# A change to a kernel

A Trainium2 kernel in Tile for eight cores. Each change is traced through the code before it is run; then its result is given, and at the end why.

## The inputs

From the reference program:

~~~python
D_MODEL = 2048
BATCH = 1
SEQ = 256
DEPTH = 1
HEAD_DIM = 128
SB_HEADS = 6
SB_BLOCK = 128
DIL_GROUPS = ((128, 1), (512, 4), (2048, 16))
DIL_HEADS_PER_GROUP = 2
DIL_HEADS = DIL_HEADS_PER_GROUP * len(DIL_GROUPS)
GLA_HEADS = 4
GLA_DK = 128
GLA_DV = 256
GLA_GATE_RANK = 16
GLA_GATE_TAU = 16.0
GLA_CHUNK = 64
N_BRANCH = 3
D_FF = -(-8 * D_MODEL // (3 * 256)) * 256
N_MOD = 6
EPS = 1e-6
SB_W = SB_HEADS * HEAD_DIM
DIL_W = DIL_HEADS * HEAD_DIM
DIL_OUT_W = DIL_HEADS_PER_GROUP * HEAD_DIM
GLA_QK_W = GLA_HEADS * GLA_DK
GLA_V_W = GLA_HEADS * GLA_DV
IN_SPLITS = (SB_W, SB_W, SB_W, DIL_W, DIL_W, DIL_W, GLA_QK_W, GLA_QK_W, GLA_V_W, GLA_V_W, GLA_GATE_RANK, N_BRANCH * D_MODEL)
IN_WIDTH = sum(IN_SPLITS)
kernel_name = "hybrid_sb_dilated_gla_adaln_block"
_drawn_inputs = setup_float32
def setup_float32(seed: int = 0) -> dict:
    key = jax.random.key(0)
    ks = jax.random.split(key, 20)
    L, D = DEPTH, D_MODEL
    def normal(k, shape, scale):
        return jax.random.normal(k, shape, jnp.float32) * scale
    return {
        "x": normal(ks[0], (BATCH, SEQ, D), 1.0),
        "c": normal(ks[1], (BATCH, D), 1.0),
        "w_ada": normal(ks[2], (L, D, N_MOD * D), 0.5 * D ** -0.5),
        "b_ada": normal(ks[3], (L, N_MOD * D), 0.02),
        "norm1_gain": 1.0 + normal(ks[4], (L, D), 0.02),
        "norm2_gain": 1.0 + normal(ks[5], (L, D), 0.02),
        "w_in": normal(ks[6], (L, D, IN_WIDTH), D ** -0.5),
        "sb_q_gain": 1.0 + normal(ks[7], (L, HEAD_DIM), 0.02),
        "sb_k_gain": 1.0 + normal(ks[8], (L, HEAD_DIM), 0.02),
        "dil_q_gain": 1.0 + normal(ks[9], (L, HEAD_DIM), 0.02),
        "dil_k_gain": 1.0 + normal(ks[10], (L, HEAD_DIM), 0.02),
        "w_gla_a": normal(ks[11], (L, GLA_GATE_RANK, GLA_QK_W), GLA_GATE_RANK ** -0.5),
        "b_gla_a": normal(ks[12], (L, GLA_QK_W), 0.02),
        "gla_out_gain": 1.0 + normal(ks[13], (L, GLA_DV), 0.02),
        "w_br_sb": normal(ks[14], (L, SB_W, D), SB_W ** -0.5),
        "w_br_dil": normal(ks[15], (L, DIL_OUT_W, D), DIL_OUT_W ** -0.5),
        "w_br_gla": normal(ks[16], (L, GLA_V_W, D), GLA_V_W ** -0.5),
        "w_out": normal(ks[17], (L, D, D), D ** -0.5),
        "w_ffn_in": normal(ks[18], (L, D, 2 * D_FF), D ** -0.5),
        "w_ffn_out": normal(ks[19], (L, D_FF, D), D_FF ** -0.5),
    }
def setup_float32(seed=0):
    import zlib
    import numpy as np
    out = dict(_drawn_inputs(seed))
    spreads = {}
    factors = {'norm1_gain': 8.0,
     'norm2_gain': 8.0,
     'sb_q_gain': 28.673,
     'sb_k_gain': 30.827,
     'dil_q_gain': 8.0,
     'dil_k_gain': 8.0,
     'w_gla_a': 2.965,
     'b_gla_a': 41.957,
     'gla_out_gain': 8.0}
    for name, (base, spread) in spreads.items():
        noise = np.random.default_rng([zlib.crc32(name.encode()), seed]).standard_normal(out[name].shape)
        drawn = base * np.exp(spread * noise) if base else spread * noise
        out[name] = __import__('jax').numpy.asarray(drawn.astype(out[name].dtype))
    for name, factor in factors.items():
        out[name] = (out[name] * factor).astype(out[name].dtype)
    return out
def setup_inputs():
    return {k: jnp.asarray(v).astype(jnp.bfloat16) for k, v in setup_float32(0).items()}
~~~

## The kernel

This version passes the check below. Parts that the changes do not touch are left out, as marked.

~~~python
from contextlib import ExitStack
import concourse.bass as bass
from concourse import mybir
C8 = ("core_a", "core_b", "hbm")
AF = mybir.ActivationFunctionType
ALU = mybir.AluOpType
AX = mybir.AxisListType
bf = mybir.dt.bfloat16
f32 = mybir.dt.float32
i32 = mybir.dt.int32
EPS = 1e-6
G = [list(range(8))]
DF = 5632
DFC = 704
GATE0 = 7696
def input_shard_spec():
    return {
        "w_br_sb": (None, None, C8),
        "w_br_dil": (None, None, C8),
        "w_br_gla": (None, None, C8),
        "w_out": (None, None, C8),
        "w_ffn_out": (None, C8, None),
        "norm2_gain": (None, C8),
    }
def kernel(tc, ins, outs):
    nc = tc.nc
    out = outs[0]
    V, S, P, T, SP = nc.vector, nc.scalar, nc.gpsimd, nc.tensor, nc.sync
    x = ins["x"][0]
    w_ada = ins["w_ada"][0]
    w_in = ins["w_in"][0]
    w_fi = ins["w_ffn_in"][0]
    w_fo = ins["w_ffn_out"][0]
    with tc.sbuf_pool(name="w", bufs=1) as wp, tc.sbuf_pool(name="s", bufs=1) as sp, \
# ... lines 35 to 38 left out
        def ps():
            cnt[0] += 1
            if pps[0] is not None and cnt[0] % 2:
                return pps[0].tile([128, 512], f32, name="pb")
            return pp.tile([128, 512], f32, name="ps")
        cur = [sp]
        tps = []
        class _TP:
            def tile(self, *a, **k):
                return tps[-1].tile(*a, **k)
# ... lines 49 to 51 left out
        def st(shape, name, dt=f32):
            return cur[-1].tile(shape, dt, name=name)
        ada_t = [wp.tile([128, 16, 256], bf, name=f"ada{i}") for i in range(4)]
        AW = wp.tile([128, 16, 1152], bf, name="AW")
        GW = wp.tile([128, 3, 16, 256], bf, name="GW")
        BR = wp.tile([128, 16, 256], bf, name="BR")
        WO = wp.tile([128, 16, 256], bf, name="WO")
        FI = wp.tile([128, 16, 1408], bf, name="FI")
        hist = []
        depth = [0]
        def ld(o, i, after=None):
            d = SP.dma_start(out=o, in_=i)
            if after is not None:
                tc.add_manual_dep(d.ins, after.ins.name,
                                  mybir.DependencyInfo(mybir.DependencyClass.Sync, mybir.DependencyReason.DATA))
            hist.append(d.ins)
            if depth[0] and len(hist) > depth[0]:
                tc.add_manual_dep(d.ins, hist[-1 - depth[0]].name,
                                  mybir.DependencyInfo(mybir.DependencyClass.Sync, mybir.DependencyReason.DATA))
        def kp(ap):
            return ap.rearrange("(k p) n -> p k n", p=128)
        apos = [0]
        def al(shape, dt=f32):
            n = 1
            for d in shape[1:]:
                n *= d
            w = n * (2 if dt == f32 else 1)
            v = FI[:].rearrange("p k n -> p (k n)")[:, 18432 - apos[0] - w:18432 - apos[0]]
            apos[0] += w
            if dt == f32:
                v = v.bitcast(f32)
            if len(shape) == 3:
                v = v.rearrange("p (a b) -> p a b", a=shape[1])
            return v
        cw = xpool.tile([16, 128], bf, name="cw")
        n1w = xpool.tile([16, 128], bf, name="n1w")
        ba = xpool.tile([6, 256], bf, name="ba")
        gw = xpool.tile([5, 128], bf, name="gw")
        ng = xpool.tile([2, 256], bf, name="ng")
        x32 = xpool.tile([128, 512], bf, name="x32")
# ... lines 92 to 94 left out
        S.dma_start(out=cw[:], in_=ins["c"].rearrange("o (k p) -> (o k) p", p=128))
        S.dma_start(out=n1w[:], in_=ins["norm1_gain"].rearrange("o (k p) -> (o k) p", p=128))
        def ldx(e, q):
            e.dma_start(out=xn[:, :, q * 512:(q + 1) * 512],
                        in_=x[:, q * 512:(q + 1) * 512].rearrange("(b p) d -> p b d", p=128))
        S.preload_act_table_set("natural_log_exp_and_others")
        pid = SP.partition_id()
        def load_ada(t, j, parts=2, after=None):
            src = kp(w_ada[:, bass.ds(pid * 256 + j * 2048, 256)])
            n = 16 // parts
            for i in range(parts):
                ld(t[:, i * n:(i + 1) * n, :], src[:, i * n:(i + 1) * n, :], after)
        SP.dma_start(out=x32[:], in_=x[bass.ds(pid * 32, 32), :].rearrange("t (q f) -> (t q) f", q=4))
        SP.dma_start(out=ba[:], in_=ins["b_ada"].rearrange("o (j n) -> (o j) n", j=6)[:, bass.ds(pid * 256, 256)])
        load_ada(ada_t[0], 1)
        m_ss = st([128, 1], "m_ss")
        junk = xpool.tile([128, 512], bf, name="junk")
        i_ss = S.activation(junk[:], x32[:], AF.Square, accum_out=m_ss[:])
        load_ada(ada_t[1], 0, 2, i_ss)
        ldx(SP, 0)
        pid = nc.partition_id()
        hd = pid % 4
        role = (7 - pid) // 4 * 3 + pid // 6 + pid // 7
        ET = mybir.EngineType
        tc.switch_hint({e: role for e in (ET.PE, ET.Activation, ET.DVE, ET.Pool, ET.SP)}, 4, "role")
        def late_loads():
            for i, nm in enumerate(("sb_q_gain", "sb_k_gain", "dil_q_gain", "dil_k_gain")):
                SP.dma_start(out=gw[i:i + 1, :], in_=ins[nm][:, :])
            SP.dma_start(out=ng[0:1, :], in_=ins["norm2_gain"][:, :])
            SP.dma_start(out=ng[1:2, :], in_=ins["gla_out_gain"][:, :])
            SP.dma_start(out=gw[4:5, :], in_=ins["b_gla_a"][:, bass.ds(hd * 128, 128)])
            SP.dma_start(out=wga_b[:], in_=ins["w_gla_a"][0][:, bass.ds(hd * 128, 128)])
            SP.dma_start(out=xs[:], in_=x[:, bass.ds(pid * 256, 256)].rearrange("(b p) d -> p b d", p=128))
        ones_f = st([128, 256], "ones_f")
        V.memset(ones_f[:], 1.0)
# ... lines 130 to 134 left out
        P.affine_select(out=id_f[:], in_=ones_f[:, 0:128], pattern=[[-1, 128]], compare_op=ALU.is_equal,
                        fill=0.0, base=0, channel_multiplier=1)
# ... lines 137 to 139 left out
        P.affine_select(out=sel[:], in_=ones_f[:, 0:32], pattern=[[-4, 32]], compare_op=ALU.is_ge,
                        fill=0.0, base=0, channel_multiplier=1)
        P.affine_select(out=sel[:], in_=sel[:], pattern=[[4, 32]], compare_op=ALU.is_ge,
                        fill=0.0, base=3, channel_multiplier=-1)
        mo = [st([128, 3, 128], f"mo{h}", bf) for h in range(2)]
        for h in range(2):
            P.memset(mo[h][:], 0.0)
        def ptb():
            return ps()[:].bitcast(bf)
# ... lines 149 to 152 left out
        ce = st([128, 16], "ce")
        S.activation(ce[:], cT[:], AF.Exp, scale=-1.0)
        V.tensor_scalar_add(ce[:], ce[:], 1.0)
        V.reciprocal(ce[:], ce[:])
# ... lines 157 to 165 left out
        def ada_mm(t):
            p = ps()
            for m in range(2):
                for k in range(16):
                    T.matmul(p[:, m:m + 1], lhsT=t[:, k, m * 128:(m + 1) * 128], rhs=sc[:, k:k + 1],
                             start=k == 0, stop=k == 15)
            return p
        def bada(j):
            return baT[:, j, :]
        def exchange(name, dst, src, hold=None, **pat):
            if hold is not None:
                tc.hold_ready_signals(G, hold.ins, stream=name)
            with tc.collective(replica_groups=G, shared_outs=[dst], sems=1, stream=name) as cc:
                (recv,) = cc.sems
                inc = cc.remote_dma_broadcast_einops(dst, src, remote_sem=recv, **pat)
                cc.wait_inc(recv, inc, acquire=[dst])
            return cc.last_trigger
        def allgather(name, dst, src, hold=None):
            return exchange(name, dst, src, hold, repeat="R p f -> S p R f")
        def alltoall(name, dst, src, hold=None):
            return exchange(name, dst, src, hold, rearrange="R p S f -> S p R f")
        e_ss = st([128, 8, 1], "e_ss")
        allgather("ss", e_ss[:], m_ss[:])
        m_ada = st([128, 4], "m_ada")
        e_ada = st([128, 8, 4], "e_ada")
        pj = ada_mm(ada_t[0])
        V.tensor_tensor(m_ada[:, 2:4], pj[:, 0:2], bada(1), op=ALU.add)
        smat = xpool.tile([128, 8, 32], f32, name="smat")
        L1 = st([128, 258], "L1")
        invr = xpool.tile([128, 256], f32, name="invr")
# ... lines 196 to 207 left out
        for tb in range(2):
            T.matmul(pS[:, 256 + tb:257 + tb], lhsT=smf[:, tb * 128:(tb + 1) * 128], rhs=ones_f[:, 0:1],
                     start=True, stop=True)
        S.activation(L1[:], pS[:, 0:258], AF.Ln, scale=1.0 / 2048, bias=eps_t[:])
        S.activation(invr[:], L1[:, 0:256], AF.Exp, scale=0.5)
        S.activation(rstd[:], L1[:], AF.Exp, scale=-0.5)
        pj = ada_mm(ada_t[1])
        V.tensor_tensor(m_ada[:, 0:2], pj[:, 0:2], bada(0), op=ALU.add)
        V.tensor_copy(xn[:, 0, 512:514], m_ada[:, 0:2])
        allgather("ada", e_ada[:], m_ada[:])
        def front():
            V.scalar_tensor_tensor(a1[:].rearrange("p (r m) -> p r m", r=8), e_ada[:, :, 2:4], 1.0,
                                   vT[:, 0:16].rearrange("p (r m) -> p r m", r=8), op0=ALU.add, op1=ALU.mult)
            V.tensor_copy(sh1[:].rearrange("p (r m) -> p r m", r=8), e_ada[:, :, 0:2])
        def late_vecs(pv):
            gTw = tp.tile([5, 128], f32, name="gTw")
            V.tensor_copy(gTw[:], gw[:])
            ngw = tp.tile([2, 256], f32, name="ngw")
            V.tensor_copy(ngw[:], ng[:])
            T.transpose(pv[:, 0:5], gTw[:], id_f[0:5, 0:5])
            for m in range(2):
                T.transpose(pv[:, 6 + 2 * m:8 + 2 * m], ngw[:, m * 128:(m + 1) * 128], id_f[0:2, 0:2])
            V.tensor_copy(gT[:], pv[:, 0:5])
            V.tensor_copy(nT[:], pv[:, 6:10].rearrange("p (m w) -> p w m", m=2))
        h = st([128, 16, 256], "h", bf)
        pxs = [None] * 4
        def xtrans(q):
            for kk in range(4):
                k = q * 4 + kk
                for tb in range(2):
                    T.transpose(pxs[q][:, kk * 256 + tb * 128:kk * 256 + (tb + 1) * 128],
                                xn[:, tb, k * 128:(k + 1) * 128], id_b[:])
        def make_h(q):
            for kk in range(4):
                k = q * 4 + kk
                t = tp.tile([128, 256], f32, name="ht")
                S.activation(t[:], invr[:], AF.Copy, scale=sh1[:, k:k + 1])
                V.scalar_tensor_tensor(h[:, k, :], pxs[q][:, kk * 256:(kk + 1) * 256], a1[:, k:k + 1], t[:],
                                       op0=ALU.mult, op1=ALU.add)
        sg = st([128, 3, 2, 256], "sg")
        def load_gates(bs=(0, 1, 2)):
            for b in bs:
                src = kp(w_in[:, bass.ds(pid * 256 + GATE0 + b * 2048, 256)])
                for i in range(2):
                    SP.dma_start(out=GW[:, b, i * 8:(i + 1) * 8, :], in_=src[:, i * 8:(i + 1) * 8, :])
        def gate(b, m):
            p = ps()
            for k in range(16):
                T.matmul(p[:, 0:256], lhsT=GW[:, b, k, m * 128:(m + 1) * 128], rhs=h[:, k, :], start=k == 0, stop=k == 15)
            g = tp.tile([128, 256], f32, name="gt")
            gi = V.tensor_tensor(g[:], p[:, 0:256], nrstd[:], op=ALU.mult)
            V.tensor_scalar_min(g[:], g[:], 43.0)
            S.activation(g[:], g[:], AF.Exp)
            S.activation(g[:], g[:], AF.Ln, bias=1.0)
            S.activation(sg[:, b, m, :], g[:], AF.Exp, scale=-1.0)
            return gi
        def wave(cols, first=False):
            if first:
                xe = ExitStack()
                xtp = xe.enter_context(tc.psum_pool(name="xt", bufs=4))
                for q in range(4):
                    pxs[q] = xtp.tile([128, 1024], bf, name="xt")
                xtrans(0)
                front()
                make_h(0)
                V.tensor_scalar_mul(nrstd[:], rstd[:, 0:256], -1.0)
                V.scalar_tensor_tensor(erow[:], invr[:], EPS, invr[:], op0=ALU.mult, op1=ALU.mult)
            pl = [pp.tile([128, 512], f32, name="ps") for _ in cols]
            for k in range(16):
                if first and k % 4 == 2 and k < 12:
                    xtrans(k // 4 + 1)
                    make_h(k // 4 + 1)
                for p, (lo, w) in zip(pl, cols):
                    T.matmul(p[0:w, 0:256], lhsT=AW[:, k, lo:lo + w], rhs=h[:, k, :], start=k == 0, stop=k == 15)
            if first:
                late_vecs(xtp.tile([128, 1024], bf, name="xt")[:].bitcast(f32))
                xe.close()
            return pl
        def vnat(lo, w, dst):
            for tb in range(2):
                p = ps()
                for k in range(16):
                    T.matmul(p[:, 0:w], lhsT=h[:, k, tb * 128:(tb + 1) * 128], rhs=AW[:, k, lo:lo + w],
                             start=k == 0, stop=k == 15)
                S.activation(dst[:, tb, :], p[:, 0:w], AF.Copy, scale=rstd[:, 256 + tb:257 + tb])
        def load_cols(pieces, cuts, wx=False):
            for n, (lo, hi) in enumerate(zip(cuts[:-1], cuts[1:])):
                for dlo, src in pieces:
                    SP.dma_start(out=AW[:, lo:hi, dlo:dlo + src.shape[1]], in_=kp(src)[:, lo:hi, :])
                if wx and n < 3:
                    ldx(SP, n + 1)
            if wx:
                late_loads()
        def load_attn(c):
            load_cols([(0, c(0, 0, 384)), (384, c(768, 0, 128))], (0, 2, 6, 10, 16), True)
            load_cols([(512, c(768, 128, 256))], (0, 4, 8, 10, 12, 16))
            load_cols([(768, c(1536, 0, 384))], (0, 2, 4, 6, 8, 10, 12, 14, 16))
            load_gates()
        def qk_ss(p):
            sq = tp.tile([128, 256], bf, name="sq")
            S.activation(sq[:], p[:, 0:256], AF.Square)
            p2 = ps2()
            T.matmul(p2[:, 0:256], lhsT=ones_b[:], rhs=sq[:], start=True, stop=False)
            T.matmul(p2[:, 0:256], lhsT=ones_b[:], rhs=erow[:], start=False, stop=True)
            return p2
        def qk_fin(p, p2, gain, qh):
            r = tp.tile([128, 256], f32, name="qkr")
            S.activation(r[:], p2[:, 0:256], AF.Ln, scale=1.0 / 128)
            S.activation(r[:], r[:], AF.Exp, scale=-0.5)
            V.scalar_tensor_tensor(qh, p[:, 0:256], gain, r[:], op0=ALU.mult, op1=ALU.mult)
        def ps2():
            return pps[0].tile([128, 512], f32, name="pb")
        def common_qkv(gcol, mid=None, setup=None):
            qk = al([128, 6, 256])
            pl = wave([(i * 128, 128) for i in range(4)], first=True)
            if setup is not None:
                setup()
            gq = st([128, 2], "gq")
            V.tensor_scalar_mul(gq[:, 0:1], gT[:, gcol:gcol + 1], 128.0 ** -0.5)
            V.tensor_copy(gq[:, 1:2], gT[:, gcol + 1:gcol + 2])
            open_ps(arm_pb)
            vv = st([128, 2, 384], "vv", bf)
            p45 = []
            for i in range(4, 6):
                p = ps2()
                for k in range(16):
                    T.matmul(p[:, 0:256], lhsT=AW[:, k, i * 128:(i + 1) * 128], rhs=h[:, k, :], start=k == 0, stop=k == 15)
                p45.append(p)
                for n in (2 * i - 8, 2 * i - 7):
                    p2 = qk_ss(pl[n])
                    qk_fin(pl[n], p2, gq[:, 1:2] if n >= 3 else gq[:, 0:1], qk[:, n, :])
            pv_ = []
            if mid is not None:
                for tb in range(2):
                    p2 = qk_ss(p45[tb])
                    qk_fin(p45[tb], p2, gq[:, 1:2], qk[:, 4 + tb, :])
                mid(qk)
            for tb in range(2):
                p = pp.tile([128, 512], f32, name="ps")
                for k in range(16):
                    T.matmul(p[:, 0:384], lhsT=h[:, k, tb * 128:(tb + 1) * 128], rhs=AW[:, k, 768:1152],
                             start=k == 0, stop=k == 15)
                if mid is None:
                    p2 = qk_ss(p45[tb])
                    qk_fin(p45[tb], p2, gq[:, 1:2], qk[:, 4 + tb, :])
                S.activation(vv[:, tb, :], p[:, 0:384], AF.Copy, scale=rstd[:, 256 + tb:257 + tb])
            return qk, vv
        def arm_sb():
            i = pid % 2
            def c(base, lo, n):
                return w_in[:, bass.ds(i * 384 + (base + lo), n)]
            load_attn(c)
            mlt = st([128, 128], "mlt")
            P.affine_select(out=mlt[:], in_=ones_f[:, 0:128], pattern=[[1, 128]], compare_op=ALU.is_gt,
# ... lines 362 to 368 left out
            U = st([128, 128], "U", bf)
# ... lines 370 to 373 left out
            def f_z(hh):
# ... lines 375 to 378 left out
                az = tp.tile([128, 384], f32, name="az")
                S.activation(az[:], z[:, 0:384], AF.Abs)
                S.activation(az[:], az[:], AF.Exp, scale=-1.0)
                S.activation(az[:], az[:], AF.Ln, bias=1.0)
                sps = tp.tile([128, 384], f32, name="sps")
                V.scalar_tensor_tensor(sps[:], z[:, 0:384], 0.0, az[:], op0=ALU.max, op1=ALU.add)
                lr = tp.tile([128, 384], bf, name="lr")
                V.tensor_tensor(lr[:], sps[:], nm[:].rearrange("p a b -> p (a b)"), op=ALU.mult)
                lb = tp.tile([128, 384], f32, name="lb")
                V.tensor_tensor(lb[:], z[:, 0:384], sps[:], op=ALU.subtract)
                st8[hh] = [lr, lb]
            def f_a(hh):
# ... lines 391 to 397 left out
                w = tp.tile([128, 384], bf, name="wsb")
                S.activation(w[:], lb[:], AF.Exp)
                wm = w[:].rearrange("p (a b) -> p a b", a=3)[:, 0:3:2, :]
                V.tensor_tensor(wm, wm, mltb[:].unsqueeze(1).to_broadcast([128, 2, 128]), op=ALU.mult)
                st8[hh] = w
            def f_o(hh):
                w = st8[hh]
                o = ps()
                vs = [vv[:, tb, hh * 128:(hh + 1) * 128] for tb in range(2)]
                T.matmul(o[:, 0:128], lhsT=vs[0], rhs=w[:, 0:128], start=True, stop=True)
                T.matmul(o[:, 128:256], lhsT=vs[0], rhs=w[:, 128:256], start=True, stop=False)
                T.matmul(o[:, 128:256], lhsT=vs[1], rhs=w[:, 256:384], start=False, stop=True)
                V.tensor_copy(mo[0][:, hh, :], o[:, 0:128])
                V.tensor_copy(mo[1][:, hh, :], o[:, 128:256])
            f_z(0)
            f_z(1)
            f_z(2)
            gate(0, 0)
            f_a(0)
            f_a(1)
            gate(0, 1)
            f_o(0)
            f_a(2)
            f_o(1)
            gate(1, 0)
            f_o(2)
        def arm_dil(i):
            def c(base, lo, n):
                return w_in[:, base + i * 384 + lo:base + i * 384 + lo + n]
            load_attn(lambda b_, lo, n: c(2304 + b_, lo, n))
            heads = [3 * i + n for n in range(3)]
            bias = al([128, 3, 256])
            PT = st([128, 3, 384], "PT", bf)
            prs = []
            def setup():
                di = st([128, 256], "di", i32)
                P.iota(di[:], pattern=[[-1, 256]], base=128, channel_multiplier=1)
                df = st([128, 256], "df")
                V.tensor_copy(df[:], di[:])
                dm = st([128, 256], "dm", i32)
                dmf = st([128, 256], "dmf")
                for n, hd_ in enumerate(heads):
                    sl = 2.0 ** (-8.0 * (hd_ + 1) / 6.0)
                    g = hd_ // 2
                    if g == 0:
                        V.tensor_scalar(dmf[:], df[:], 128.5, -1e30, op0=ALU.is_gt, op1=ALU.mult)
                    else:
                        V.tensor_single_scalar(dm[:], di[:], 3 if g == 1 else 15, op=ALU.bitwise_and)
                        V.tensor_copy(dmf[:], dm[:])
                        V.tensor_scalar(dmf[:], dmf[:], 0.5, -1e30, op0=ALU.is_gt, op1=ALU.mult)
# ... lines 448 to 450 left out
            ORD = (0, 2, 1)
            pair = i
            def attn(qk):
# ... lines 454 to 456 left out
                for tb in range(2):
                    W = 128 + 128 * tb
# ... lines 459 to 464 left out
                    pr = st([128, 3, W], f"pr{tb}", bf)
                    for q, (lo, hi) in enumerate(((0, 2), (2, 3))):
                        v = lg[:, lo:hi, :].rearrange("p g s -> p (g s)")
                        j = pair if q == 0 else 1 - pair
                        V.reduce_max(nmx[:, tb, j:j + 1], v, axis=AX.X, negate=True)
                        S.activation(v, v, AF.Exp, bias=nmx[:, tb, j:j + 1], accum_out=sm[:, tb, j:j + 1])
                        V.reciprocal(rc[:, tb, j:j + 1], sm[:, tb, j:j + 1])
                        V.tensor_scalar_mul(pr[:, lo:hi, :], lg[:, lo:hi, :], rc[:, tb, j:j + 1])
                    prs.append(pr)
                ls = st([128, 2, 2], "ls")
                S.activation(ls[:], sm[:], AF.Ln)
                V.tensor_tensor(ls[:], ls[:], nmx[:], op=ALU.subtract)
                for tb in range(2):
                    V.tensor_copy(mo[tb][:, 2, 0:2], ls[:, tb, :])
                    V.tensor_tensor(mo[tb][:, 2, 2:4], ls[:, tb, :], mo[tb][:, 2, 0:2], op=ALU.subtract)
                gate(0, 0)
                gate(0, 1)
                gate(1, 0)
            qk, vv = common_qkv(2, attn, setup)
            for tb in range(2):
                pq = ps()[:].bitcast(bf)
                n = 0
                for g in range(3):
                    for sb in range(tb + 1):
                        T.transpose(pq[:, n * 128:(n + 1) * 128], prs[tb][:, g, sb * 128:(sb + 1) * 128], id_b[:])
                        n += 1
                if tb == 0:
                    V.tensor_copy(PT[:, :, 0:128], pq[:, 0:384].rearrange("p (g t) -> p g t", g=3))
                else:
                    V.tensor_copy(PT[:, :, 128:384], pq[:, 0:768].rearrange("p (g t) -> p g t", g=3))
            for q, ns in enumerate(((0, 1), (2,))):
                j = pair if q == 0 else 1 - pair
                o = ps()
                for n in ns:
# ... lines 499 to 503 left out
                    for sb in range(2):
                        T.matmul(o[:, 128:256], lhsT=vv[:, sb, g * 128:(g + 1) * 128],
                                 rhs=PT[:, n, 128 + sb * 128:256 + sb * 128],
                                 start=n == ns[0] and sb == 0, stop=n == ns[-1] and sb == 1)
                for hf in range(2):
                    V.tensor_copy(mo[hf][:, j, :], o[:, hf * 128:hf * 128 + 128])
        def arm_gla():
            def c(base, n):
                return w_in[:, bass.ds(hd * n + base, n)]
            load_cols([(0, c(4608, 128)), (128, c(5120, 128)), (256, c(6656, 256))], (0, 2, 6, 10, 16), True)
            load_cols([(768, w_in[:, 7680:7696])], (0, 16))
            load_cols([(512, c(5632, 256))], (0, 2, 4, 6, 8, 10, 12, 14, 16))
            load_gates()
            LV = (64, 32, 16, 8)
            lq = {b: al([128, 256], bf) for b in LV}
            lk = {b: al([128, 256], bf) for b in LV}
            for b in LV:
                P.memset(lq[b][:], 0.0)
                P.memset(lk[b][:], 0.0)
            it = st([128, 128], "it", i32)
            is_ = st([128, 128], "is", i32)
            P.iota(it[:], pattern=[[1, 128]], base=0, channel_multiplier=0)
            P.iota(is_[:], pattern=[[0, 128]], base=0, channel_multiplier=1)
            V.tensor_tensor(it[:], it[:], is_[:], op=ALU.bitwise_xor)
            xf = st([128, 128], "xf")
# ... lines 529 to 545 left out
            R = rstd[:, 0:256]
# ... lines 547 to 561 left out
            S.activation(ab[:], la[:], AF.Abs)
            S.activation(ab[:], ab[:], AF.Exp, scale=-1.0)
            S.activation(ab[:], ab[:], AF.Ln, bias=1.0)
            V.scalar_tensor_tensor(la[:], la[:], 0.0, ab[:], op0=ALU.min, op1=ALU.subtract)
            V.tensor_scalar_max(la[:], la[:], -160.0)
            cum = st([128, 256], "cum")
            V.tensor_tensor_scan(cum[:], ones_f[:], la[:], 0.0, op0=ALU.mult, op1=ALU.add)
            vv = st([128, 2, 256], "vvg", bf)
            vnat(512, 256, vv)
            sig = al([128, 2, 256])
            V.tensor_scalar(sig[:], rs[:], -1.0, 43.0, op0=ALU.mult, op1=ALU.min)
            S.activation(sig[:], sig[:], AF.Exp)
            S.activation(sig[:], sig[:], AF.Ln, bias=1.0)
            S.activation(sig[:], sig[:], AF.Exp, scale=-1.0)
            V.tensor_tensor(rs[:], rs[:], sig[:], op=ALU.mult)
            gate(0, 0)
            gate(0, 1)
            D = tp.tile([128, 256], f32, name="Dl")
            V.tensor_scalar(D[:], cum[:], cum[:, 127:128], None, op0=ALU.subtract)
            E = D
            S.activation(E[:, 0:128], D[:, 0:128], AF.Exp, scale=-1.0 / 16)
            S.activation(E[:, 128:256], D[:, 128:256], AF.Exp, scale=1.0 / 16)
            l128 = st([128, 256], "l128", bf)
            V.tensor_tensor(l128[:, 0:128], E[:, 0:128], ks[:, 0:128], op=ALU.mult)
            V.tensor_tensor(l128[:, 128:256], E[:, 128:256], qs[:, 128:256], op=ALU.mult)
            s128 = ps()
            T.matmul(s128[:, 0:128], lhsT=l128[:, 0:128], rhs=l128[:, 128:256], start=True, stop=True)
            Sx = st([128, 128], "Sx", bf)
            V.tensor_copy(Sx[:], s128[:, 0:128])
            cv = cum[:].rearrange("p (n b) -> p n b", b=8)
            D0 = tp.tile([128, 256], f32, name="Dl")
            V.tensor_tensor(D0[:].rearrange("p (n b) -> p n b", b=8), cv, cv[:, :, 3:4].to_broadcast([128, 32, 8]),
                            op=ALU.subtract)
            E0 = al([128, 2, 256])
            S.activation(E0[:, 0, :], D0[:], AF.Exp, scale=1.0 / 16)
            S.activation(E0[:, 1, :], D0[:], AF.Exp, scale=-1.0 / 16)
            q0 = st([128, 256], "q0", bf)
            k0 = st([128, 256], "k0", bf)
# ... lines 600 to 608 left out
            for b in LV:
                n = 128 // b
                cv = cum[:].rearrange("p (n b) -> p n b", b=2 * b)
                Dl = tp.tile([128, 256], f32, name="Dl")
                Dv = Dl[:].rearrange("p (n b) -> p n b", b=2 * b)
                V.tensor_tensor(Dv, cv, cv[:, :, b - 1:b].to_broadcast([128, n, 2 * b]), op=ALU.subtract)
                S.activation(Dv[:, :, 0:b], Dv[:, :, 0:b], AF.Exp, scale=-1.0 / 16)
                S.activation(Dv[:, :, b:2 * b], Dv[:, :, b:2 * b], AF.Exp, scale=1.0 / 16)
                def hv(t, o):
                    return t[:].rearrange("p (n b) -> p n b", b=2 * b)[:, :, o:o + b]
# ... lines 619 to 624 left out
                tl = tp.tile([128, 2, 128], bf, name="tl")
                V.tensor_tensor(tl[:], pb[:, 0:256].rearrange("p (a b) -> p a b", a=2),
                                mk[b][:].unsqueeze(1).to_broadcast([128, 2, 128]), op=ALU.mult)
                P.tensor_tensor(Sd[:], Sd[:], tl[:], op=ALU.add)
            gate(1, 0)
            o = ps()
            for m in range(2):
# ... lines 632 to 640 left out
            ro = st([128, 256], "ro")
            S.activation(ro[:], ss[:, 0:256], AF.Ln, scale=1.0 / 256, bias=eps_t[:])
            S.activation(ro[:], ro[:], AF.Exp, scale=-0.5)
            for m in range(2):
                V.tensor_tensor(rs[:, m, :], rs[:, m, :], ro[:], op=ALU.mult)
                for hf in range(2):
                    V.scalar_tensor_tensor(mo[hf][:, m, :], o[:, m * 256 + hf * 128:m * 256 + hf * 128 + 128],
                                           nT[:, 1, m:m + 1], rs[:, m, hf * 128:(hf + 1) * 128],
                                           op0=ALU.mult, op1=ALU.mult)
        arm_pb = [None]
        def open_ps(a_):
            pps[0] = a_[0].enter_context(tc.psum_pool(name="pb", bufs=4))
        for arm in tc.Switch(role, 4, hint="role"):
            with tc.sbuf_pool(name=f"arm{arm}", bufs=1) as ap_, \
# ... lines 655 to 657 left out
                arm_pb[0] = ae
                pps[0] = None
                apos[0] = 0
                if arm == 3:
                    arm_gla()
                elif arm == 0:
                    arm_sb()
                else:
                    arm_dil(arm - 1)
                cur.pop()
# ... lines 668 to 674 left out
        for i in range(2):
            ld(BR[:, 8 + i * 4:12 + i * 4, :], kp(ins["w_br_gla"][0])[:, i * 4:i * 4 + 4, :])
        load_ada(ada_t[2], 2, 4)
        for i in range(4):
            ld(WO[:, i * 4:(i + 1) * 4, :], kp(ins["w_out"][0])[:, i * 4:(i + 1) * 4, :])
        load_ada(ada_t[3], 4, 4)
        load_ada(ada_t[0], 3, 4)
        gsrc = kp(w_fi[:, bass.ds(pid * DFC, DFC)])
        usrc = kp(w_fi[:, bass.ds(pid * DFC + DF, DFC)])
        FO = AW[:].rearrange("p k n -> p (k n)")[:, 0:12288].rearrange("p (c n) -> p c n", c=6)
        def load_fi(c, after):
            lo, w, g0, u0 = ((0, 256, 0, 640), (256, 384, 256, 896), (640, 64, 1280, 1344))[c]
            if c == 2:
                ld(FI[:, :, g0:g0 + w], gsrc[:, :, lo:lo + w], after)
                ld(FI[:, :, u0:u0 + w], usrc[:, :, lo:lo + w], after)
                return
            for src, o in ((gsrc, g0), (usrc, u0)):
                for i in range(4):
                    ks_ = slice(i * 4, i * 4 + 4)
                    ld(FI[:, ks_, o:o + w], src[:, ks_, lo:lo + w], after)
        def load_fo():
            for c in range(5):
                ld(FO[:, c, :], w_fo[c * 128:(c + 1) * 128, :])
            ld(FO[0:64, 5, :], w_fo[640:704, :])
        def fi_blk(k, ci):
            return FI[:, k, ci * 128:ci * 128 + 128]
        post = es.enter_context(tc.sbuf_pool(name="post", bufs=1))
        cur.append(post)
        tps.append(es.enter_context(tc.sbuf_pool(name="tpost", bufs=2)))
        pps[0] = es.enter_context(tc.psum_pool(name="pbx", bufs=4))
        AWf = AW[:].rearrange("p k n -> p (k n)")
        GWf = GW[:].rearrange("p b k n -> p (b k n)")
        def gv(i):
            return GWf[:, i * 2048:(i + 1) * 2048].rearrange("p (r f) -> p r f", r=8)
        eo = [v.rearrange("p (r a t) -> p r a t", r=8, a=3)
              for v in (ada_t[1][:].rearrange("p k n -> p (k n)")[:, 0:3072], AWf[:, 12288:15360])]
        ey = [h[:].rearrange("p k t -> p (k t)")[:, hf * 2048:(hf + 1) * 2048].rearrange("p (r a t) -> p r a t", r=8, a=2)
              for hf in range(2)]
        ex = [t[:].rearrange("p k n -> p (k n)")[:, 0:2112].rearrange("p (r a t) -> p r a t", r=8, a=2)
              for t in (BR, ada_t[2])]
        my = [st([128, 2, 128], f"my{hf}", bf) for hf in range(2)]
        mx1 = [st([128, 2, 132], f"mx{hf}", bf) for hf in range(2)]
        x1 = st([128, 2, 256], "x1")
        for hf in range(2):
            P.memset(mx1[hf][:], 0.0)
        def fl(t):
            return t[:].rearrange("p a b -> p (a b)")
        def fl4(t):
            return t[:].rearrange("p r a b -> p r (a b)")
        for hf in range(2):
            tr_o = allgather(f"o{hf}", eo[hf].rearrange("p r a t -> p r (a t)"), fl(mo[hf]))
        P.memset(FO[64:128, 5, :], 0.0)
        gi = gate(1, 1)
        gate(2, 0)
        gate(2, 1)
        load_fi(0, None)
        px = ps()[:].bitcast(bf)
        for m in range(2):
            for tb in range(2):
                T.transpose(px[:, m * 256 + tb * 128:m * 256 + (tb + 1) * 128], xs[:, tb, m * 128:(m + 1) * 128], id_b[:])
        xT = st([128, 2, 256], "xT", bf)
        V.tensor_copy(xT[:], px[:, 0:512].rearrange("p (m t) -> p m t", m=2))
        def proj(rhs):
            p = ps()
            for m in range(2):
                for n, (kb, r) in enumerate(rhs):
                    T.matmul(p[:, m * 128:(m + 1) * 128], lhsT=BR[:, kb, m * 128:(m + 1) * 128], rhs=r,
                             start=n == 0, stop=n == len(rhs) - 1)
            return p
        for hf in range(2):
            tsl = slice(hf * 128, hf * 128 + 128)
            prod = []
            def gated(b, p):
                t = tp.tile([128, 2, 128], f32, name=f"yb{b}")
                V.tensor_tensor(t[:], p[:, 0:256].rearrange("p (m t) -> p m t", m=2), sg[:, b, :, tsl], op=ALU.mult)
                prod.append(t)
            oa, ob = (eo[hf][:, 6 + i, 0:2, :] for i in range(2))
            la4, lb4 = (eo[hf][:, 6 + i, 2, 0:4] for i in range(2))
            d4 = tp.tile([128, 4], f32, name="d4")
            V.tensor_tensor(d4[:], lb4, la4, op=ALU.subtract)
            d2 = tp.tile([128, 2], f32, name="d2")
            V.tensor_tensor(d2[:], d4[:, 0:2], d4[:, 2:4], op=ALU.add)
            V.tensor_scalar_min(d2[:], d2[:], 43.0)
            S.activation(d2[:], d2[:], AF.Exp)
            V.tensor_scalar_add(d2[:], d2[:], 1.0)
            V.reciprocal(d2[:], d2[:])
            dw = tp.tile([128, 2, 128], bf, name="dw")
            for j in range(2):
                V.tensor_scalar_mul(dw[:, j, :], id_b[:], d2[:, j:j + 1])
            od = tp.tile([128, 2, 128], bf, name="od")
            V.tensor_tensor(od[:], oa, ob, op=ALU.subtract)
            p0 = proj([(i, eo[hf][:, 4 + i // 3, i % 3, :]) for i in range(6)])
            pw = ps()
            T.matmul(pw[:, 0:256], lhsT=ones_b[:], rhs=dw[:].rearrange("p j t -> p (j t)"), start=True, stop=True)
            mix = tp.tile([128, 2, 128], bf, name="mix")
            V.tensor_tensor(mix[:], pw[:, 0:256].rearrange("p (j t) -> p j t", j=2), od[:], op=ALU.mult)
            V.tensor_tensor(mix[:], mix[:], ob, op=ALU.add)
            gated(0, p0)
            p2 = proj([(8 + i, eo[hf][:, i // 2, i % 2, :]) for i in range(8)])
            gated(2, p2)
            gated(1, proj([(6 + j, mix[:, j, :]) for j in range(2)]))
# ... lines 776 to 778 left out
        g1 = st([128, 2], "g1")
        pj = ada_mm(ada_t[2])
        V.tensor_tensor(g1[:], pj[:, 0:2], bada(2), op=ALU.add)
        s2 = st([128, 2], "s2")
        pj = ada_mm(ada_t[3])
        V.tensor_tensor(s2[:], pj[:, 0:2], bada(4), op=ALU.add)
        a2 = st([128, 2], "a2")
        V.scalar_tensor_tensor(a2[:], s2[:], 1.0, nT[:, 0, :], op0=ALU.add, op1=ALU.mult)
        pj = ada_mm(ada_t[0])
        for hf in range(2):
            V.tensor_tensor(mx1[hf][:, :, 128:129].rearrange("p m o -> p (m o)"), pj[:, 0:2], bada(3), op=ALU.add)
        sqx = []
        for hf in range(2):
            tsl = slice(hf * 128, hf * 128 + 128)
            p = ps()
            for m in range(2):
# ... lines 795 to 797 left out
            sq = tp.tile([128, 2, 128], bf, name="sqx")
            for m in range(2):
                V.scalar_tensor_tensor(x1[:, m, tsl], p[:, m * 128:(m + 1) * 128], g1[:, m:m + 1], xT[:, m, tsl],
                                       op0=ALU.mult, op1=ALU.add)
            S.activation(sq[:], x1[:, :, tsl], AF.Square)
            for m in range(2):
                S.activation(mx1[hf][:, m, 0:128], x1[:, m, tsl], AF.Copy, scale=a2[:, m:m + 1])
            sqx.append(sq)
        for hf in range(2):
            p2 = ps()
            for m in range(2):
                T.matmul(p2[:, 0:1], lhsT=sqx[hf][:, m, :], rhs=ones_b[:, 0:1], start=m == 0, stop=m == 1)
            V.tensor_copy(mx1[hf][:, 0, 130:131], p2[:, 0:1])
            xi = V.tensor_tensor(mx1[hf][:, 0, 131:132], p2[:, 0:1], mx1[hf][:, 0, 130:131], op=ALU.subtract)
            tr_x = allgather(f"x{hf}", ex[hf].rearrange("p r a t -> p r (a t)"), fl(mx1[hf]), tr_y)
            if hf == 0:
                load_fi(1, xi)
                load_fi(2, xi)
                load_ada(ada_t[1], 5, 4, xi)
                load_fo()
        x1n = st([128, 2, 256], "x1n")
        for hf in range(2):
            p = ps()
            for m in range(2):
                T.transpose(p[:, m * 128:(m + 1) * 128], x1[:, m, hf * 128:hf * 128 + 128], id_f[:])
            V.tensor_copy(x1n[:, hf, :], p[:, 0:256])
        bsb = st([128, 11], "bsb")
        act = [st([128, 6, 128], f"act{hf}", bf) for hf in range(2)]
        mp = [gv(hf) for hf in range(2)]
        ep = [gv(2 + hf) for hf in range(2)]
        mf = [st([128, 256], f"mf{hf}", bf) for hf in range(2)]
        ef = [gv(4 + hf) for hf in range(2)]
        ub = st([128, 1], "ub")
        for hf in range(2):
            P.memset(act[hf][:], 0.0)
        r2 = [st([128, 128], f"r2{hf}") for hf in range(2)]
        def stats2(hf):
            tot = st([128, 1], f"tot{hf}")
            V.reduce_sum(tot[:], ex[hf][:, :, 0, 130:132], axis=AX.XY)
            dg = tp.tile([128, 128], f32, name="dg")
            V.tensor_scalar_mul(dg[:], id_f[:], tot[:])
            p = ps()
            T.matmul(p[:, 0:128], lhsT=ones_f[:, 0:128], rhs=dg[:], start=True, stop=True)
            S.activation(r2[hf][:], p[:, 0:128], AF.Ln, scale=1.0 / 2048, bias=eps_t[:])
            S.activation(r2[hf][:], r2[hf][:], AF.Exp, scale=-0.5)
        def blk_mm(hf, ci):
            p = ps()
            N = 129 if hf == 0 else 128
            for k in range(16):
                T.matmul(p[:, 0:N], lhsT=fi_blk(k, ci), rhs=ex[hf][:, k // 2, k % 2, 0:N], start=k == 0, stop=k == 15)
            return p
        def blk_ev(hf, ci, p):
            if hf == 0:
                V.tensor_copy(bsb[:, ci:ci + 1], p[:, 128:129])
            t = tp.tile([128, 128], f32, name="ft")
            V.tensor_tensor(t[:], p[:, 0:128], r2[hf][:], op=ALU.mult)
            return t
        def ffn_group(hf, cis, first=False):
            for ci in cis:
                pg_ = blk_mm(hf, ci)
                pu_ = blk_mm(hf, 5 + ci)
                if first:
                    stats2(hf)
                    first = False
                tg = blk_ev(hf, ci, pg_)
                tu = blk_ev(hf, 5 + ci, pu_)
                S.activation(tg[:], tg[:], AF.Silu, bias=bsb[:, ci:ci + 1])
                V.scalar_tensor_tensor(act[hf][:, ci, :], tu[:], bsb[:, 5 + ci:6 + ci], tg[:], op0=ALU.add, op1=ALU.mult)
        def ffn_tail(hf):
            tt = blk_ev(hf, 10, blk_mm(hf, 10))
            if hf == 0:
                V.tensor_copy(ub[0:64, :], bsb[64:128, 10:11])
            tu = tp.tile([64, 128], f32, name="ftu")
            V.tensor_copy(tu[:], tt[64:128, :])
            S.activation(tt[0:64, :], tt[0:64, :], AF.Silu, bias=bsb[0:64, 10:11])
            V.scalar_tensor_tensor(act[hf][0:64, 5, :], tu[:], ub[0:64, :], tt[0:64, :], op0=ALU.add, op1=ALU.mult)
# ... lines 874 to 880 left out
        ffn_tail(1)
        pj = ada_mm(ada_t[1])
        g2 = st([128, 2], "g2")
        V.tensor_tensor(g2[:], pj[:, 0:2], bada(5), op=ALU.add)
# ... lines 885 to 891 left out
        for hf in range(2):
            for n in range(4):
                p = ps()
                for c in range(6):
                    T.matmul(p[:, 0:512], lhsT=act[hf][:, c, :], rhs=FO[:, c, n * 512:(n + 1) * 512],
                             start=c == 0, stop=c == 5)
                dst = mp[hf][:, 2 * n:2 * n + 2, :].rearrange("p a b -> p (a b)")
                if n % 2 == 0:
                    V.tensor_copy(dst, p[:, 0:512])
                else:
                    S.copy(dst, p[:, 0:512])
            alltoall(f"p{hf}", ep[hf], mp[hf], tr_x)
        for hf in range(2):
# ... lines 905 to 907 left out
            t = tp.tile([128, 256], f32, name="fin")
# ... lines 909 to 913 left out
~~~

## The check

Each version is built for the chip and then run in the instruction-level simulator with its race detector on. The run must end, and the outputs must be finite and agree with the reference within bounds. A version can fail by a data race, a semaphore race, a deadlock, NaN or inf, wrong values, a read of memory that it has not written, or a refusal by the build. The simulator fills memory that was never written with NaN and refuses most reads of bytes that still belong to an earlier tile. Tile gives a tile its slot at its first write; tiles of one tag take their slots in the order in which the code first writes them, while other ready work may be reordered; a deadlock over slots is found when the kernel is built.

## Change 1, to the kernel above

~~~diff
--- before.py
+++ after.py
@@ -244,22 +244,34 @@
                 S.activation(t[:], invr[:], AF.Copy, scale=sh1[:, k:k + 1])
                 V.scalar_tensor_tensor(h[:, k, :], pxs[q][:, kk * 256:(kk + 1) * 256], a1[:, k:k + 1], t[:],
                                        op0=ALU.mult, op1=ALU.add)
-        sg = st([128, 3, 2, 256], "sg")
+        sg = st([128, 2, 2, 256], "sg")
+        sg0 = st([128, 2, 256], "sg0", bf)
         def load_gates(bs=(0, 1, 2)):
             for b in bs:
                 src = kp(w_in[:, bass.ds(pid * 256 + GATE0 + b * 2048, 256)])
                 for i in range(2):
                     SP.dma_start(out=GW[:, b, i * 8:(i + 1) * 8, :], in_=src[:, i * 8:(i + 1) * 8, :])
-        def gate(b, m):
+        eo10 = [v.rearrange("p (r a t) -> p r a t", r=10, a=3)
+                for v in (ada_t[1][:].rearrange("p k n -> p (k n)")[:, 0:3840],
+                          AW[:].rearrange("p k n -> p (k n)")[:, 12288:16128])]
+        eo = [v[:, 0:8, :, :] for v in eo10]
+        def gate(b, m, w=None, dst=None):
             p = ps()
             for k in range(16):
-                T.matmul(p[:, 0:256], lhsT=GW[:, b, k, m * 128:(m + 1) * 128], rhs=h[:, k, :], start=k == 0, stop=k == 15)
+                T.matmul(p[:, 0:256], lhsT=GW[:, b, k, m * 128:(m + 1) * 128] if w is None else w(k),
+                         rhs=h[:, k, :], start=k == 0, stop=k == 15)
             g = tp.tile([128, 256], f32, name="gt")
             gi = V.tensor_tensor(g[:], p[:, 0:256], nrstd[:], op=ALU.mult)
             V.tensor_scalar_min(g[:], g[:], 43.0)
             S.activation(g[:], g[:], AF.Exp)
             S.activation(g[:], g[:], AF.Ln, bias=1.0)
-            S.activation(sg[:, b, m, :], g[:], AF.Exp, scale=-1.0)
+            if dst is not None:
+                for hf in range(2):
+                    S.activation(dst[hf], g[:, hf * 128:hf * 128 + 128], AF.Exp, scale=-1.0)
+            elif b == 0:
+                S.activation(sg0[:, m, :], g[:], AF.Exp, scale=-1.0)
+            else:
+                S.activation(sg[:, b - 1, m, :], g[:], AF.Exp, scale=-1.0)
             return gi
         def wave(cols, first=False):
             if first:
@@ -298,11 +310,11 @@
                     ldx(SP, n + 1)
             if wx:
                 late_loads()
-        def load_attn(c):
+        def load_attn(c, bs=(0, 1, 2)):
             load_cols([(0, c(0, 0, 384)), (384, c(768, 0, 128))], (0, 2, 6, 10, 16), True)
             load_cols([(512, c(768, 128, 256))], (0, 4, 8, 10, 12, 16))
             load_cols([(768, c(1536, 0, 384))], (0, 2, 4, 6, 8, 10, 12, 14, 16))
-            load_gates()
+            load_gates(bs)
         def qk_ss(p):
             sq = tp.tile([128, 256], bf, name="sq")
             S.activation(sq[:], p[:, 0:256], AF.Square)
@@ -424,7 +436,7 @@
         def arm_dil(i):
             def c(base, lo, n):
                 return w_in[:, base + i * 384 + lo:base + i * 384 + lo + n]
-            load_attn(lambda b_, lo, n: c(2304 + b_, lo, n))
+            load_attn(lambda b_, lo, n: c(2304 + b_, lo, n), (1, 2))
             heads = [3 * i + n for n in range(3)]
             bias = al([128, 3, 256])
             PT = st([128, 3, 384], "PT", bf)
@@ -477,10 +489,8 @@
                 for tb in range(2):
                     V.tensor_copy(mo[tb][:, 2, 0:2], ls[:, tb, :])
                     V.tensor_tensor(mo[tb][:, 2, 2:4], ls[:, tb, :], mo[tb][:, 2, 0:2], op=ALU.subtract)
-                gate(0, 0)
-                gate(0, 1)
-                gate(1, 0)
             qk, vv = common_qkv(2, attn, setup)
+            gate(1, 0)
             for tb in range(2):
                 pq = ps()[:].bitcast(bf)
                 n = 0
@@ -513,7 +523,9 @@
             load_cols([(0, c(4608, 128)), (128, c(5120, 128)), (256, c(6656, 256))], (0, 2, 6, 10, 16), True)
             load_cols([(768, w_in[:, 7680:7696])], (0, 16))
             load_cols([(512, c(5632, 256))], (0, 2, 4, 6, 8, 10, 12, 14, 16))
-            load_gates()
+            load_gates((0,))
+            load_cols([(896, w_in[:, bass.ds((hd + 2) % 4 * 128 + (GATE0 + 1536), 128)])], (0, 8, 16))
+            load_gates((1, 2))
             LV = (64, 32, 16, 8)
             lq = {b: al([128, 256], bf) for b in LV}
             lk = {b: al([128, 256], bf) for b in LV}
@@ -576,6 +588,7 @@
             V.tensor_tensor(rs[:], rs[:], sig[:], op=ALU.mult)
             gate(0, 0)
             gate(0, 1)
+            gate(0, 0, lambda k: AW[:, k, 896:1024], [mo[hf][:, 2, :] for hf in range(2)])
             D = tp.tile([128, 256], f32, name="Dl")
             V.tensor_scalar(D[:], cum[:], cum[:, 127:128], None, op0=ALU.subtract)
             E = D
@@ -706,8 +719,6 @@
         GWf = GW[:].rearrange("p b k n -> p (b k n)")
         def gv(i):
             return GWf[:, i * 2048:(i + 1) * 2048].rearrange("p (r f) -> p r f", r=8)
-        eo = [v.rearrange("p (r a t) -> p r a t", r=8, a=3)
-              for v in (ada_t[1][:].rearrange("p k n -> p (k n)")[:, 0:3072], AWf[:, 12288:15360])]
         ey = [h[:].rearrange("p k t -> p (k t)")[:, hf * 2048:(hf + 1) * 2048].rearrange("p (r a t) -> p r a t", r=8, a=2)
               for hf in range(2)]
         ex = [t[:].rearrange("p k n -> p (k n)")[:, 0:2112].rearrange("p (r a t) -> p r a t", r=8, a=2)
@@ -721,9 +732,11 @@
             return t[:].rearrange("p a b -> p (a b)")
         def fl4(t):
             return t[:].rearrange("p r a b -> p r (a b)")
+        gbase = (13 - pid) // 8 * 3 + (13 - pid) // 7
+        for hf in range(2):
+            V.tensor_copy(eo10[hf][:, 8:10, 2, :], sg0[:, :, hf * 128:hf * 128 + 128])
         for hf in range(2):
             tr_o = allgather(f"o{hf}", eo[hf].rearrange("p r a t -> p r (a t)"), fl(mo[hf]))
-        P.memset(FO[64:128, 5, :], 0.0)
         gi = gate(1, 1)
         gate(2, 0)
         gate(2, 1)
@@ -746,7 +759,12 @@
             prod = []
             def gated(b, p):
                 t = tp.tile([128, 2, 128], f32, name=f"yb{b}")
-                V.tensor_tensor(t[:], p[:, 0:256].rearrange("p (m t) -> p m t", m=2), sg[:, b, :, tsl], op=ALU.mult)
+                if b:
+                    g = sg[:, b - 1, :, tsl]
+                else:
+                    g = eo10[hf].rearrange("p (f r) a t -> p f r a t", r=2)[:, bass.ds(gbase, 1), :, 2, :]
+                    g = g.rearrange("p f r t -> p (f r) t")
+                V.tensor_tensor(t[:], p[:, 0:256].rearrange("p (m t) -> p m t", m=2), g, op=ALU.mult)
                 prod.append(t)
             oa, ob = (eo[hf][:, 6 + i, 0:2, :] for i in range(2))
             la4, lb4 = (eo[hf][:, 6 + i, 2, 0:4] for i in range(2))
@@ -815,6 +833,7 @@
                 load_fi(2, xi)
                 load_ada(ada_t[1], 5, 4, xi)
                 load_fo()
+        P.memset(FO[64:128, 5, :], 0.0)
         x1n = st([128, 2, 256], "x1n")
         for hf in range(2):
             p = ps()
~~~

### Trace

1. Inventory in diff order.
   - `sg` shrinks to two branches. New `sg0` is `[128, 2, 256]` bf16 in pool `sp`.
   - `eo10` gives ten-row views of `ada_t[1]` (columns 0:3840) and `AW` (12288:16128). `eo` becomes rows 0:8 of it.
   - `gate` gains `w` and `dst`. Branch 0 goes to `sg0`, branches 1 and 2 to `sg[:, b - 1]`.
   - `load_attn` gains `bs`. `arm_dil` passes `(1, 2)`.
   - `attn` loses three gates, and `gate(1, 0)` comes after `common_qkv`.
   - `arm_gla` loads `AW` columns 896:1024 and runs a third branch-0 gate into `mo[hf][:, 2, :]`.
   - `gbase` is new, and two copies move `sg0` into rows 8:10 of `eo10`.
   - The `P.memset` of `FO[64:128, 5, :]` moves after `load_fo()`.
   - `gated` reads branch 0 from `eo10` at a dynamic row pair.

2. Roles. `role = (7 - pid) // 4 * 3 + pid // 6 + pid // 7`. For pid 0 to 3 this is 3 (GLA). For pid 4 and 5 it is 0 (SB). For pid 6 it is 0 + 1 + 0 = 1, and for pid 7 it is 0 + 1 + 1 = 2, both dilated.

3. Do the helper columns match their consumers? A core's gate columns begin at `pid * 256 + GATE0`, so pid 6 starts at GATE0 + 1536 and pid 7 at GATE0 + 1792. The helper starts at `(hd + 2) % 4 * 128 + GATE0 + 1536`. For hd 0 the offset is 256 (pid 7, m = 0), for hd 1 it is 384 (pid 7, m = 1), for hd 2 it is 0 (pid 6, m = 0), and for hd 3 it is 128 (pid 6, m = 1). So gathered rows 0 and 1 serve pid 7, and rows 2 and 3 serve pid 6.

4. Does `gbase` choose those rows? For pid 0, 13 // 8 * 3 + 13 // 7 = 3 + 1 = 4. For pid 5, 8 // 8 * 3 + 8 // 7 = 4. For pid 6, 0 + 7 // 7 = 1. For pid 7, 0 + 6 // 7 = 0. With pairs, f = 4 is rows 8 and 9, f = 1 is rows 2 and 3, and f = 0 is rows 0 and 1. Five pairs exist, so no index leaves the view. The sliced pair becomes `[128, 2, 128]` and matches the PSUM view. Mapping and shapes close.

5. Bounds of the views. One `eo10` is 10 * 3 * 128 = 3840 elements. `ada_t[1]` holds 16 * 256 = 4096. `AW` holds 16 * 1152 = 18432, and the view ends at 16128. `FO` ends at 12288, so it does not meet the view. Inside one row of `AW` the GLA arm uses columns 0:784 and then 896:1024 of 1152, which are disjoint.

6. The moved memset. `load_fo` writes `FO[0:64, 5, :]`, while the memset writes partitions 64 to 127. They are disjoint, and the memset is still traced ahead of the output matmuls that read `FO[:, c, ...]` with c = 5. Tile orders those through the tile's history. This closes.

7. The extra GLA gate. `lhsT` is `AW[:, k, 896:1024]`, a 128-by-128 bf16 operand, and `rhs` is `h[:, k, :]` with 256 columns, so the PSUM output is 1024 bytes in one bank. The two Exp activations write 128 columns each to `mo[hf][:, 2, :]`, after the earlier zero memset. The printed GLA stores use m = 0 and 1 only, so plane 2 is not overwritten by them. The branch-1 and branch-2 weights are still loaded after it. This closes.

8. The dilated arm. `GW[:, 0]` is no longer loaded there. The remaining gates are `gate(1, 0)` in the arm and `gate(1, 1)`, `gate(2, 0)`, `gate(2, 1)` after the switch, which read planes 1 and 2. No printed gate on these cores reads plane 0. Removing gates from `mid` only shortens the sequence of first writes on the PSUM tags, and `gate(1, 0)` now comes after the two V accumulations. No printed line shows a wait on a tile freed later.

9. Who writes `sg0`? The only printed write is `S.activation(sg0[:, m, :], g[:], AF.Exp, scale=-1.0)`, reached when `dst` is None and `b == 0`. On the SB arm `gate(0, 0)` and `gate(0, 1)` reach it with both m. On the GLA arm the same two calls reach it, and the third call has `dst`. On the dilated arm `gate(0, 0)` and `gate(0, 1)` were removed, and the calls after the switch have b = 1 and 2. So on pid 6 and pid 7 nothing writes `sg0`. The name is new, so an unchanged left-out line cannot initialize it, and the diff adds no memset of it.

10. Who reads `sg0`? After the switch, outside any role test, stands `V.tensor_copy(eo10[hf][:, 8:10, 2, :], sg0[:, :, hf * 128:hf * 128 + 128])`. It runs on all eight cores, for hf = 0 and 1. On pid 6 the first copy takes 2 * 128 elements per partition from `sg0`, none of them written on that core. Pid 7 does the same. Pool `sp` is open from the start and this tile has its own name with one buffer, so the bytes are not initialized by another name. The simulator has filled them with NaN.

11. Does the later selection excuse this read? On pid 6 and pid 7 `gbase` is 1 and 0, so `gated` does not multiply rows 8 and 9. The allgather writes destination rows 0:8 from `mo`, so the NaN is not sent to another core. The output arithmetic therefore need not become NaN or wrong. The copy itself still consumes unwritten memory, and the check names that as a failure. The existing code clears padding before moving it: `P.memset(mo[h][:], 0.0)` covers planes never used in arithmetic, and `P.memset(mx1[hf][:], 0.0)` covers column 129.

12. Remaining places. `eo10` rows 0:8 and 8:10 do not overlap between gather and copy. Row 0:8 reads in `gated` follow the gather's `acquire=[dst]`. The later `load_ada(ada_t[1], 5, 4, xi)` overwrites `ada_t[1]`, with `xi` behind the use of the projections and Tile tracking the reuse. The Vector multiply has one PSUM input and one SBUF input, which is legal: the Trainium skill, PSUM page, allows at most one PSUM tensor input to a VectorE instruction. No second fault is found there.

13. Weighing. The row mapping, bounds and reuse hold on the printed lines. The unconditional copy of `sg0` reads never-written bytes on the two dilated cores on every schedule, before the branch products. The forecast is a failure by reading unwritten memory. The residual doubt is that the copied rows are discarded there, so a check looking only at final values could miss it, and a finite-value check could report the same read as NaN.

Verdict before the run: it reads memory that it has not written, or goes out of bounds (chance of passing: 22 in 100).

### Result

The version read memory that it had not written, or went out of bounds.

~~~text
concourse.bass_interp.WorkerFailure: Worker process crashed during simulation: 7 (exit code 1), 8 (exit code 1)
Worker 7 raised RuntimeError: Attempt to read data for sbuf tensor sg0_402 (id: 52) accessed memory that's uninitialized
(The other workers' errors are in this exception's `raised`, and on stderr.)
~~~

## Trying a fix

Steps 9 and 10 found this fault: the message names `sg0_402` as uninitialized, in workers 7 and 8, which would be pid 6 and 7 counted from one. As long as the copies run on every core, all of `sg0` must be written on every core before them; clearing it where it is made covers every arm.

~~~diff
--- before.py
+++ after.py
@@ -247,4 +247,5 @@
         sg = st([128, 2, 2, 256], "sg")
         sg0 = st([128, 2, 256], "sg0", bf)
+        P.memset(sg0[:], 0.0)
         def load_gates(bs=(0, 1, 2)):
             for b in bs:
~~~

The memset covers all 512 columns of `sg0` before the switch, as the memset of `mo` does for its planes. Tile orders the Exp writes of the other arms and both copies after it. No tile is added, so space is unchanged. The remaining risk is a fault that the stopped run hid, in the dynamic read of `eo10`, the reuse of its buffers by the gathers, or the bounds on bf16 gates. The printed lines show none. Chance of passing: 86 in 100.

The patched version passed the check.

The patched version passed, so the hidden faults that the forecast feared did not show; it was not run on a chip. The patch gives the copies written bytes but only quiets the check: on pid 6 and pid 7 zeros are copied in place of stale bytes, and `gated` uses neither. No part of the change is given up. A memset of `sg0` in `arm_dil` alone would serve too, and spare the other arms an overwritten clear.

## Why change 1 failed

The rule that decides the case is that a `V.tensor_copy` may not read a tile before it is written; it comes from the check and its message, and it holds even where the value is discarded. Before the change each arm ran `gate(0, 0)` and `gate(0, 1)`, so branch 0 had a writer on all cores. By the printed code a chip would copy stale bytes that no printed line uses, so only the checker objects.

The trace in hindsight. The forecast was right, and steps 9 and 10 decided it. The result settles the doubts of step 13: the discarded copy is refused at the read, with no NaN reported.

Step 7 says near its end "The branch-1 and branch-2 weights are still loaded after it", where "it" is the extra gate. False: `load_gates((1, 2))` stands near the start of `arm_gla`, before that `gate` call; of the extra gate's own lines, it follows only the helper columns' load. Nothing rests on that.

Step 12 names no second fault, and the run of the patched version shows none.

To carry over. When a change drops a tile's producing calls from one arm of a role switch, check every reader after the join on the cores of that arm, even where a later dynamic index discards the result.
